# A change to a kernel

A Trainium2 kernel in raw Bass. Each change is traced through the code before it is run; then its result is given, and at the end why.

## The inputs

From the reference program:

~~~python
D_MODEL = 1024
BATCH = 1
SEQ = 1024
DEPTH = 1
D_CONV_A = D_MODEL
D_CONV_B = D_MODEL
K_SHORT = 3
K_CONF = 31
D_IN = 3 * D_CONV_A + 2 * D_CONV_B + 2 * D_MODEL
N_GROUPS = 4
EXPERTS_PER_GROUP = 8
N_EXPERTS = N_GROUPS * EXPERTS_PER_GROUP
TOP_K = 2
D_EXPERT = D_MODEL // 2
BLOCK_ROWS = 128
RMS_EPS = 1e-6
LN_EPS = 1e-5
kernel_name = "hybrid_shortconv_conformer_hmoe_block"
_drawn_inputs = setup_inputs
def setup_inputs(seed: int = 0) -> dict:
    key = jax.random.key(seed)
    ks = jax.random.split(key, 24)
    D, L = D_MODEL, DEPTH
    def nrm(k, shape, scale):
        return jax.random.normal(k, shape, jnp.float32) * scale
    return {
        "x": nrm(ks[0], (BATCH, SEQ, D), 1.0),
        "c": nrm(ks[1], (BATCH, D), 1.0),
        "w_ada": nrm(ks[2], (L, D, 6 * D), 0.5 * D ** -0.5),
        "b_ada": nrm(ks[3], (L, 6 * D), 0.02),
        "g_norm1": 1.0 + nrm(ks[4], (L, D), 0.05),
        "w_in": nrm(ks[5], (L, D, D_IN), D ** -0.5),
        "conv_a": nrm(ks[6], (L, K_SHORT, D_CONV_A), K_SHORT ** -0.5),
        "w_a_out": nrm(ks[7], (L, D_CONV_A, D), D_CONV_A ** -0.5),
        "conv_b": nrm(ks[8], (L, K_CONF, D_CONV_B), K_CONF ** -0.5),
        "b_conv_b": nrm(ks[9], (L, D_CONV_B), 0.02),
        "ln_conv_g": 1.0 + nrm(ks[10], (L, D_CONV_B), 0.05),
        "ln_conv_b": nrm(ks[11], (L, D_CONV_B), 0.02),
        "w_b_out": nrm(ks[12], (L, D_CONV_B, D), D_CONV_B ** -0.5),
        "w_o": nrm(ks[13], (L, D, D), D ** -0.5),
        "g_norm2": 1.0 + nrm(ks[14], (L, D), 0.05),
        "w_router_g": nrm(ks[15], (L, D, N_GROUPS), D ** -0.5),
        "b_router_g": nrm(ks[16], (L, N_GROUPS), 0.01),
        "w_router_e": nrm(ks[17], (L, D, N_EXPERTS), D ** -0.5),
        "b_router_e": nrm(ks[18], (L, N_EXPERTS), 0.01),
        "w_gate": nrm(ks[19], (L, N_EXPERTS, D, D_EXPERT), D ** -0.5),
        "w_up": nrm(ks[20], (L, N_EXPERTS, D, D_EXPERT), D ** -0.5),
        "w_down": nrm(ks[21], (L, N_EXPERTS, D_EXPERT, D), D_EXPERT ** -0.5),
        "g_final": 1.0 + nrm(ks[22], (D,), 0.05),
    }
def setup_inputs(seed=0):
    import zlib
    import numpy as np
    out = dict(_drawn_inputs(seed))
    spreads = {}
    factors = {'b_conv_b': 8.0,
     'ln_conv_g': 6.513,
     'ln_conv_b': 8.0,
     'g_norm2': 3.245,
     'b_router_g': 8.0,
     'b_router_e': 6.962}
    for name, (base, spread) in spreads.items():
        noise = np.random.default_rng([zlib.crc32(name.encode()), seed]).standard_normal(out[name].shape)
        drawn = base * np.exp(spread * noise) if base else spread * noise
        out[name] = __import__('jax').numpy.asarray(drawn.astype(out[name].dtype))
    for name, factor in factors.items():
        out[name] = (out[name] * factor).astype(out[name].dtype)
    return out
~~~

## The kernel

This version passes the check below. Parts that the changes do not touch are left out, as marked.

~~~python
from contextlib import ExitStack
import numpy as np
import concourse.bass as bass
from concourse import mybir
F32 = mybir.dt.float32
F32R = mybir.dt.float32r
I32 = mybir.dt.int32
ALU = mybir.AluOpType
ACT = mybir.ActivationFunctionType
AX_X = mybir.AxisListType.X
P = 128
RMS_EPS = 1e-6
# ... lines 13 to 21 left out
PS_SLOT = [0, 1, 2, 3, 0, 1, 2]
ROW_CONV_A, ROW_BIAS_B, ROW_LN_G, ROW_LN_B, ROW_G1, ROW_SH, ROW_SC, ROW_C = 31, 34, 35, 36, 37, 38, 39, 40
N_ROWS = 41
# ... lines 25 to 29 left out
CREDIT_DOWN = 2
def slab_turn(n):
    j = n - 8 * NK
    slot = j % 3
    before = [8 * NK - 4, 8 * NK - 1, 8 * NK - 2][j] if j < 3 else n - 3
    return slot, 8 * W_PER_ROUND[slot] + j // 3, before
def encoder_block(nc, x, c, w_ada, b_ada, g_norm1, w_in, conv_a, w_a_out, conv_b, b_conv_b, ln_g, ln_b,
                  w_b_out, w_o, g_norm2, w_rg, b_rg, w_re, b_re, w_gate, w_up, w_down, g_final, out):
    S, D = x.shape
    KT = D // P
    NT = S // P
    H = S // 2
    KB, KA = conv_b.shape[0], conv_a.shape[0]
    PAD_B, PAD_A = KB // 2, KA // 2
    NG = w_rg.shape[1]
    NE = w_re.shape[1]
    EPG = NE // NG
    F = w_gate.shape[2]
    FT = F // P
    PAIRS = 2 * S
    NBLK = PAIRS // P + NE
    NR = NG + NE
    assert D == S == 1024 and KT == 8 and NT == 8 and F == 512 and NBLK % 2 == 0
    with ExitStack() as ctx:
        base = (nc.sbuf_base + 63) // 64 * 64
        def at(name, offset, shape, dtype):
            return nc.alloc_sbuf_tensor_at(name, shape, dtype, offset=base + offset)
        T4 = 4 * D
        oA, oAl, oB, oBl = 0, 8 * T4, 16 * T4, 24 * T4
        oW = 32 * T4
        oS = oW + 9 * T4
        oR = oS + 4 * T4
        oM = oR + 4 * T4
# ... lines 63 to 84 left out
        rows = at("rows", oR, [P, 4, D], F32)
        GT1, SH2, A2, GT2 = range(4)
        top = [oM]
        def small(name, shape, dtype=F32):
# ... lines 89 to 96 left out
        ident = small("ident", [P, P])
        ones = small("ones", [P, P])
# ... lines 99 to 103 left out
        sig_c = small("sig_c", [P, KT])
        ss = small("ss", [P, NT])
        rstd = small("rstd", [P, NT])
        msq, root, newt = small("msq", [P, NT]), small("root", [P, NT]), small("newton", [P, NT])
        assert base + top[0] <= nc.sbuf_usable_end, (base + top[0], nc.sbuf_usable_end)
        junk3 = at("junk3", oW, [P, D], F32)
        h2 = at("h2", oW + T4, [P, 2, D], F32)
        w_r = at("w_r", oW + 3 * T4, [P, KT, NR], F32)
        b_r = at("b_r", oW + 3 * T4 + 2048, [P, NR], F32)
        logits = at("logits", oW + 3 * T4 + 4096, [P, NT, NR], F32)
        tri = at("tri", oW + 3 * T4 + 8192, [P, P], F32)
        onesr = ones
        ro = [oW + 3 * T4 + 8192 + 512]
        def rt(name, shape, dtype=F32):
# ... lines 118 to 124 stand in the diff
        thr = rt("thr", [P, NT])
        blk_no = rt("blk_no", [P, NBLK])
        gsm = rt("gsm", [P, 8, NT])
        oh_g = rt("oh_g", [P, NT, NG])
        tg = rt("tg", [P, NT, NG])
        te = rt("te", [P, NT, EPG])
        le = rt("le", [P, NT, EPG])
        oh_k = rt("oh_k", [P, 2, NT, EPG])
        big = rt("big", [P, NT, NE])
# ... lines 134 to 153 stand in the diff
        C8 = 2 * D
        e_raw = at("e_raw", 0, [P, NCH, C8], F32)
# ... lines 156 to 176 stand in the diff
        d_a = dram("d_short", [D, S])
        d_g = [dram("d_gate_a", [D, S]), dram("d_gate_b", [D, S])]
# ... lines 179 to 186 stand in the diff
        s_rows_in, s_g2_in, s_wr_in = sem("bias_rows_in"), sem("gfin_in"), sem("router_in")
        st_full = [sem(f"stream_full{i}") for i in range(4)]
        st_free = [sem(f"stream_free{i}") for i in range(4)]
# ... lines 190 to 205 left out
        s_ohi, s_olo = sem("wo_hi"), sem("wo_lo")
        pe_o, s_x1, s_ss3, s_r3, s_h2 = sem("pe_o"), sem("x1_ready"), sem("ssq3"), sem("rstd3"), sem("h2_ready")
        sp_x1, sp_h2, s_h2T, s_h2Tc, s_lg, s_lgev = (sem("x1_spilled"), sem("h2_spilled"), sem("h2T_ps"), sem("h2T_sb"),
# ... lines 209 to 215 stand in the diff
        s_xz, xg_full = sem("xg_zeroed"), [sem("xg_full0"), sem("xg_full1")]
        t_done, xThi, xTlo = sem("xT_done"), sem("xT_hi_done"), sem("xT_lo_done")
# ... lines 218 to 225 stand in the diff
        s_msq, s_root = sem("mean_square"), sem("root")
        s_lnv, s_lnr = sem("ln_var"), sem("ln_root")
        block = ctx.enter_context(nc.Block())
# ... lines 229 to 238 left out
        def load_tile(sp, m, src):
            if m >= 4:
                sp.wait_ge(st_free[m % 4], m // 4)
            sp.dma_start(tile(m), src).then_inc(st_full[m % 4], 16)
# ... lines 243 to 253 left out
        def _(sp):
            def held(s, value):
                sp.wait_ge(s, value)
                sp.sem_inc(sp_step, 1)
# ... lines 258 to 277 left out
            def load_slab(n):
                slot, _, before = slab_turn(n)
# ... lines 280 to 298 left out
            load_tile(sp, M_G2, g_norm2.partition_broadcast(P).rearrange("p a n -> p (a n)"))
            for k in range(KT):
                load_tile(sp, M_WO + k, w_o[k * P:(k + 1) * P, :])
            for i in range(NT):
                load_tile(sp, M_XR + i, x[i * P:(i + 1) * P, :])
                if i == 0:
                    sp.wait_ge(pe_slab, n0 + 2 * KT + CREDIT_SLAB)
                    sp.dma_start(w_r[:, :, 0:NG], w_rg.rearrange("(k p) n -> p k n", p=P)).then_inc(s_wr_in, 16)
# ... lines 307 to 346 stand in the diff
            g = nc.gpsimd
            steps = [0]
            def step(ins):
                steps[0] += 1
                ins.then_inc(s_fill, 1)
                pool.wait_ge(s_fill, steps[0])
            def held(s, value):
                pool.wait_ge(s, value)
                pool.sem_inc(p_step, 1)
            g.memset(ones[:], 1.0)
            g.memset(mean_w[:], 1.0 / D)
            step(g.memset(ident[:], 0.0))
            step(g.affine_select(out=ident[:], in_=ident[:], compare_op=ALU.not_equal, fill=1.0, base=0,
                                 pattern=[[-1, P]], channel_multiplier=1))
            g.memset(rows[:], 0.0).then_inc(s_const, 1)
            pool.wait_ge(s_const, 1)
            pool.wait_ge(s_cols, 2)
            with pool.Fori(0, KT) as ch:
                held(dve_evac, ch * 3 + (3 + CREDIT_DVE_EVAC))
                pool.dma_start(d_a[bass.ds(ch * P, P), :], conv_acc_a[:]).then_inc(sp_a, 16)
                for q in range(2):
                    held(act_evac, ch * 4 + (3 + q + CREDIT_ACT_EVAC))
                    pool.dma_start(d_g[q][bass.ds(ch * P, P), :], gate_st[:, q, :]).then_inc(sp_g[q], 16)
                for spilled, free in ((sp_a, a_free), (sp_g[0], g_free[0]), (sp_g[1], g_free[1])):
                    pool.wait_ge(spilled, ch * 16 + 16)
                    pool.sem_inc(free, 1)
            for j in range(KT):
# ... lines 374 to 376 left out
                pool.sem_inc(st_free[(M_GA + j) % 4], 1)
            pool.wait_ge(pe_slab, NK * KT + 2 * KT + CREDIT_SLAB)
            pool.wait_ge(w_lo_done, NK * KT + 2 * KT + CREDIT_SLAB)
            step(g.affine_select(out=tri[:], in_=ones[:], compare_op=ALU.is_gt, fill=0.0, base=0,
                                 pattern=[[1, P]], channel_multiplier=-1))
# ... lines 382 to 387 stand in the diff
            for i in range(NT):
                pool.wait_ge(s_x1, i + 1)
                pool.dma_start(d_x1[i * P:(i + 1) * P, :], tile(M_XR + i)).then_inc(sp_x1, 16)
                pool.wait_ge(s_h2, i + 1)
                pool.dma_start(d_h2[i * P:(i + 1) * P, :], h2[:, i % 2, :]).then_inc(sp_h2, 16)
                pool.wait_ge(sp_x1, 16 * (i + 1))
# ... lines 394 to 417 stand in the diff
            n_blk = pool.value_load(tab[0:1, NBLK:NBLK + 1], min_val=1, max_val=NBLK - 1)
            gather(0, 0, 1)
            gather(1, 1, 2)
            with pool.Fori(0, NBLK // 2) as pair:
                for s in range(2):
                    with pool.If(pair * 2 + s < n_blk):
# ... lines 424 to 434 stand in the diff
        @block.scalar
        def _(act):
# ... lines 437 to 441 left out
            a.activation(sig_c[:], cols[:, :, ROW_C], ACT.Sigmoid).then_inc(s_sigc, 1)
            for i in range(NT):
                wait_tile(act, M_X + i)
                a.activation(junk0[:], tile(M_X + i), ACT.Square, accum_out=ss[:, i:i + 1]).then_inc(s_ssq, 1)
                take_root(0, i)
                act.wait_ge(s_rstd, i + 1)
                a.activation(xn[:, i, :], tile(M_X + i), ACT.Copy, scale=rstd[:, i:i + 1]).then_inc(s_xn, 1)
                act.wait_ge(s_xn, i + 1)
                act.sem_inc(st_free[(M_X + i) % 4], 1)
            act.sem_inc(act_evac, CREDIT_ACT_EVAC)
# ... lines 452 to 517 left out
            for j in range(KT):
# ... lines 519 to 525 left out
                if j == 3:
                    act.wait_ge(s_bc, 4)
                    a.copy(rows[:, GT2, :], ps[:, 3, :]).then_inc(s_bcev, 1)
            for k in range(KT):
                wait_tile(act, M_WO + k)
                act.wait_ge(pe_slab, n0 + 2 * KT + CREDIT_SLAB)
                a.copy(B_hi[:, k, :], tile(M_WO + k)).then_inc(s_ohi, 1)
            def h2_copy(i):
# ... lines 534 to 536 left out
                a.copy(s2[:], ps[:, 2, :]).then_inc(s_h2Tc, 1)
            for i in range(NT):
                act.wait_ge(s_x1, i + 1)
                a.activation(junk3[:], tile(M_XR + i), ACT.Square, accum_out=ss[:, i:i + 1]).then_inc(s_ss3, 1)
# ... lines 541 to 543 left out
            h2_copy(NT - 1)
            act.wait_ge(s_e, 1)
# ... lines 546 to 567 stand in the diff
                        b = pair * 2 + s
                        for q in range(2):
                            act.wait_ge(e_full[4 + q], b * 16 + 16)
                            act.wait_ge(d_used, b * 2 + (q - 1 + CREDIT_DOWN))
                            a.copy(e_hi[:, 4 + q, :], e_raw[:, 4 + q, :]).then_inc(d_hi, 1)
                        act.wait_ge(gu0, b + 1)
                        a.activation(sg[:, 0, :], ps[:, 0, 0:F // 2], ACT.Sigmoid).then_inc(sgd, 1)
                        gu_split(0, b * 32 + 64, b * 4 + 1)
                        act.wait_ge(ht_ps, b * 2 + 1)
                        a.copy(hT_hi[:, 0:2, :], ps[:, 3, 0:2 * P]).then_inc(ht_hi, 1)
                        act.wait_ge(gu_used, b * 4 + 4)
                        a.activation(sg[:, 1, :], ps[:, 0, F:F + F // 2], ACT.Sigmoid).then_inc(sgd, 1)
                        gu_split(1, b * 32 + 64, b * 4 + 2)
                        act.wait_ge(ht_ps, b * 2 + 2)
                        a.copy(hT_hi[:, 2:4, :], ps[:, 3, 4 * P:6 * P]).then_inc(ht_hi, 1)
                        gu_split(2, b * 32 + 64, b * 4 + 3)
                        x_hi(1 - s, b + 3)
# ... lines 585 to 596 stand in the diff
            v = nc.vector
            steps = [0]
            def step(ins):
                steps[0] += 1
                ins.then_inc(dv, 1)
                dve.wait_ge(dv, steps[0])
            def held(s, value):
                dve.wait_ge(s, value)
                dve.sem_inc(dve_held, 1)
# ... lines 606 to 610 left out
            def rms(stage, i):
                n = stage * NT + i + 1
                m, r, t = msq[:, i:i + 1], rstd[:, i:i + 1], newt[:, i:i + 1]
                v.tensor_scalar(m, ss[:, i:i + 1], 1.0 / D, RMS_EPS, ALU.mult, ALU.add).then_inc(s_msq, 1)
# ... lines 615 to 802 left out
            for i in range(NT):
# ... lines 804 to 806 left out
                dve.sem_inc(ev2, 1)
                wait_tile(dve, M_XR + i)
                v.tensor_tensor(xt, s1[:], xt, ALU.add).then_inc(s_x1, 1)
# ... lines 810 to 813 left out
                if i >= 2:
                    dve.wait_ge(h2_free, i - 1)
                    dve.wait_ge(s_h2T, i - 1)
                hh = h2[:, i % 2, :]
                step(v.scalar_tensor_tensor(hh, xt, rstd[:, i:i + 1], rows[:, A2, :], ALU.mult, ALU.mult))
                v.tensor_tensor(hh, hh, rows[:, SH2, :], ALU.add).then_inc(s_h2, 1)
            logits_evac(NT - 2)
            logits_evac(NT - 1)
            dve.wait_ge(s_lgev, NT)
# ... lines 823 to 837 stand in the diff
            dve.sem_inc(s_e, 1)
            dve.wait_ge(s_exp, 1)
            step(v.tensor_reduce(row(1), tg[:], AX_X, ALU.add))
            step(v.reciprocal(row(1), row(1)))
            one_hot(oh_g[:], lg, row(0), iota_g[:], NG, tg[:])
            b4 = big[:].rearrange("p i (g e) -> p i g e", g=NG)
            step(v.tensor_tensor(b4, lexp.rearrange("p i (g e) -> p i g e", g=NG), bc(oh_g[:].unsqueeze(3), [P, NT, NG, EPG]), ALU.mult))
# ... lines 845 to 852 stand in the diff
            step(v.tensor_tensor(row(4), row(4), row(3), ALU.subtract))
# ... lines 854 to 861 stand in the diff
            dve.sem_inc(s_mask, 1)
            dve.wait_ge(s_exp, 2)
            step(v.tensor_scalar(row(6), row(5), 1.0, None, ALU.add))
            step(v.reciprocal(row(6), row(6)))
# ... lines 866 to 895 stand in the diff
                dve.wait_ge(gu_hi, value)
                v.tensor_tensor(e_lo[:, q, :], e_raw[:, q, :], e_hi[:, q, :].bitcast(F32), ALU.subtract).then_inc(gu_lo, 1)
            def x_lo(slot, value):
                dve.wait_ge(xThi, value)
                v.tensor_tensor(xT_lo[:, slot, :], ps[:, 1, :], xT_hi[:, slot, :].bitcast(F32), ALU.subtract).then_inc(xTlo, 1)
# ... lines 901 to 906 left out
            def h_lo(half, value):
                dve.wait_ge(ht_hi, value)
# ... lines 909 to 917 stand in the diff
                        b = pair * 2 + s
                        for q in range(2):
                            dve.wait_ge(d_hi, b * 2 + (q + 1))
                            v.tensor_tensor(e_lo[:, 4 + q, :], e_raw[:, 4 + q, :], e_hi[:, 4 + q, :].bitcast(F32),
                                            ALU.subtract).then_inc(d_lo, 1)
                        hidden(0, b * 2 + 1, b * 2 + 1, hd0)
                        h_lo(0, b * 2 + 1)
                        gu_split(0, b * 4 + 5)
                        hidden(1, b * 2 + 2, b * 2 + 2, hd1)
                        gu_split(1, b * 4 + 6)
                        h_lo(1, b * 2 + 2)
# ... lines 929 to 951 stand in the diff
            def three(dst, st_hi, st_lo, mv_hi, mv_lo, first, last):
                t.matmul(dst, st_hi, mv_hi, start=first, stop=False)
                t.matmul(dst, st_hi, mv_lo, start=False, stop=False)
                return t.matmul(dst, st_lo, mv_hi, start=False, stop=last)
            pe.wait_ge(s_fill, 2)
            pe.wait_ge(s_par, 16 * 8)
            for k in range(KT):
                last = t.transpose(ps[:, 2, k * N_ROWS:(k + 1) * N_ROWS], prow[0:N_ROWS, k * P:(k + 1) * P], ident[0:N_ROWS, 0:N_ROWS])
            last.then_inc(s_parT, 1)
            for i in range(NT):
# ... lines 962 to 964 left out
                for k in range(KT):
                    last = t.transpose(ps[:, i % 2, k * P:(k + 1) * P], xn[:, i, k * P:(k + 1) * P], ident[:])
                last.then_inc(s_xT, 1)
            pe.wait_ge(s_macc, 1)
            pe.wait_ge(s_const, 1)
            for q in range(2):
                for k in range(KT):
                    last = t.matmul(ps[:, 3, q * KT + k:q * KT + k + 1], macc1[:, q, k * P:(k + 1) * P], ones[:, 0:1], start=True, stop=True)
            last.then_inc(s_modc, 1)
            pe.sem_inc(pe_slab, CREDIT_SLAB)
            def slab_product(slot, dst, k_ready=None):
                for k in range(KT):
                    if k_ready is not None:
                        pe.wait_ge(k_ready, k + 1)
                    for h in range(2):
                        cols_h = slice(h * H, (h + 1) * H)
                        last = three(dst[:, cols_h], w_hi[:, slot, k * P:(k + 1) * P], w_lo[:, slot, k * P:(k + 1) * P],
# ... lines 982 to 1038 left out
            def h2_transpose(i):
# ... lines 1040 to 1044 left out
                for k in range(KT):
                    last = t.transpose(ps[:, 2, k * P:(k + 1) * P], h2[:, i % 2, k * P:(k + 1) * P], ident[:])
                last.then_inc(s_h2T, 1)
            def router(i):
# ... lines 1049 to 1054 left out
                for k in range(KT):
                    last = t.matmul(ps[:, 3, 0:NR], s2[:, k * P:(k + 1) * P], w_r[:, k, :], start=(k == 0), stop=(k == KT - 1))
                last.then_inc(s_lg, 1)
            pe.wait_ge(s_mlo, KT)
            for i in range(NT):
                pe.wait_ge(ev2, KT - 1 + i)
                for k in range(KT):
                    if i == 0:
                        pe.wait_ge(s_olo, k + 1)
                    for h in range(2):
                        ch_ = slice(h * H, (h + 1) * H)
                        last = three(ps[:, i % 2, ch_], A_hi[:, k, i * P:(i + 1) * P], A_lo[:, k, i * P:(i + 1) * P],
                                     B_hi[:, k, ch_], B_lo[:, k, ch_], k == 0, k == KT - 1)
                last.then_inc(pe_o, 1)
# ... lines 1069 to 1073 left out
            h2_transpose(NT - 1)
            router(NT - 1)
            pe.wait_ge(s_mask, 1)
# ... lines 1077 to 1083 stand in the diff
            def rows_transpose(slot):
                for k in range(KT):
                    last = t.transpose(ps[:, 1, k * P:(k + 1) * P], xg[:, slot, k * P:(k + 1) * P], ident[:])
                last.then_inc(t_done, 1)
            def hidden_transpose(half):
                for f in range(2):
                    last = t.transpose(ps[:, 3, half * 4 * P + f * P:half * 4 * P + (f + 1) * P], hid[:, half, f * P:(f + 1) * P], ident[:])
                last.then_inc(ht_ps, 1)
            def gate_up(half, slot, b):
                dst = ps[:, 0, half * F:(half + 1) * F].rearrange("p (w n) -> p w n", w=2)
                for q in range(4):
                    if half == 0:
                        pe.wait_ge(gu_lo, b * 4 + (q + 1))
                    for kk in range(2):
# ... lines 1098 to 1100 left out
                        last = three(dst, xT_hi[:, slot, k * P:(k + 1) * P], xT_lo[:, slot, k * P:(k + 1) * P],
# ... lines 1102 to 1145 left out
def kernel(**inputs):
# ... lines 1147 to 1160 left out
    S, D = arrays["in_x_dram"].shape
# ... lines 1162 to 1165 left out
~~~

## The check

Each version is built for the chip and then run in the instruction-level simulator with its race detector on. The run must end, and the outputs must be finite and agree with the reference within bounds. A version can fail by a data race, a semaphore race, a deadlock, NaN or inf, wrong values, a read of memory that it has not written, or a refusal by the build. The simulator fills memory that was never written with NaN and refuses most reads of bytes that still belong to an earlier tile.

## Change 1, to the kernel above

~~~diff
--- before.py
+++ after.py
@@ -118,7 +118,7 @@
             n = int(np.prod(shape[1:])) * 4
             t = at(name, ro[0], shape, dtype)
             ro[0] += (n + 31) // 32 * 32
-            assert ro[0] <= oS
+            assert ro[0] <= oS + T4
             return t
         iota_g = rt("iota_g", [P, NT, NG])
         iota_e = rt("iota_e", [P, NT, EPG])
@@ -134,20 +134,30 @@
         e_k = rt("e_k", [P, 2, NT, NE])
         mask = rt("mask", [P, NT, NE])
         cum = rt("cum", [P, NT + 1, NE])
-        nb_e = rt("nb_e", [P, NE])
-        pend = rt("pend", [P, 2, NE])
+        cnt_e = rt("cnt_e", [NE, 1])
+        cmp_nb = rt("cmp_nb", [NE, NT])
+        nb_e = rt("nb_e", [NE, 1])
+        nb_b = rt("nb_b", [NE, P])
+        tri_i = rt("tri_i", [P, P])
+        pend_e = rt("pend_e", [NE, 1])
+        cmp_b = rt("cmp_b", [NE, NBLK + 1])
         posf = rt("posf", [P, 2, NT])
-        cmp_nb = rt("cmp_nb", [P, NE, NT])
-        cmp_b = rt("cmp_b", [1, NBLK, NE])
+        blk_i = rt("blk_i", [P, 2, NT], I32)
+        blkf = rt("blkf", [P, 2, NT])
+        rowf = rt("rowf", [P, 2, NT])
+        tok1 = rt("tok1", [P, NT])
+        inv_b = rt("inv_b", [P, 2, NT, 2, NBLK])
+        oh_r = at("oh_r", oW, [P, 2, NT, P], F32)
+        iota_r = rt("iota_r", [P, P])
+        no_row = rt("no_row", [P, NBLK])
         tab = at("tab", oM, [1, 64], I32)
         posi = at("posi", oM + 256, [P, 2, NT], I32)
-        pair_id = at("pair_id", oM + 512, [P, NT, 2, 2], I32)
         w_tok = at("w_tok", oM + 768, [P, 2, NT], F32)
-        tabf = at("tabf", oM + 1024, [1, 64], F32)
-        idx_all = at("idx_all", oM + 1280, [P, NBLK + 2, 2], I32)
-        fill = at("fill", oM + 2048, [P, (NBLK + 2) * 2], I32)
+        idx_all = at("idx_all", oM + 1280, [P, NBLK + 2], I32)
+        w_all = at("w_all", oM + 1536, [P, NBLK], F32)
         g_idx = at("g_idx", oM + 2560, [P, 2], I32)
         s_idx = at("s_idx", oM + 2592, [P, 2], I32)
+        w_blk = at("w_blk", oM + 2624, [P, 2], F32)
         hT_hi = at("hT_hi", oM + 4224, [P, FT, P], F32R)
         hT_lo = at("hT_lo", oM + 4224 + 2048, [P, FT, P], F32R)
         NCH = 6
@@ -156,21 +166,16 @@
         e_hi = at("e_hi", NCH * 4 * C8, [P, NCH, C8], F32R)
         e_lo = at("e_lo", 2 * NCH * 4 * C8, [P, NCH, C8], F32R)
         oX = 3 * NCH * 4 * C8
-        xg = at("xg", oX, [P, 2, D], F32)
-        xT_hi = at("xT_hi", oX + 2 * T4, [P, 2, KT * P], F32R)
-        xT_lo = at("xT_lo", oX + 4 * T4, [P, 2, KT * P], F32R)
-        y_sb = at("y_sb", oX + 6 * T4, [P, 2, D], F32)
+        xT_hi = at("xT_hi", oX, [P, 2, KT * P], F32R)
+        xT_lo = at("xT_lo", oX + 2 * T4, [P, 2, KT * P], F32R)
+        y_sb = at("y_sb", oX + 4 * T4, [P, 2, D], F32)
+        xg = at("xg", oX + 6 * T4, [P, 2, D], F32)
         sg = at("sg", oX + 8 * T4, [P, 2, F // 2], F32)
         hid = at("hid", oX + 8 * T4 + 2048, [P, 2, F // 2], F32)
         assert oX + 8 * T4 + 4096 <= oR
-        NF = 3
-        f_y = [at("f_y0", 4 * 4 * C8, [P, 2, D], F32), at("f_y1", 5 * 4 * C8, [P, 2, D], F32),
-               at("f_y2", (NCH + 4) * 4 * C8, [P, 2, D], F32)]
-        f_x = at("f_x", (NCH + 5) * 4 * C8, [P, 2, D], F32)
-        f_x2 = at("f_x2", (2 * NCH + 4) * 4 * C8, [P, D], F32)
-        f_t = at("f_t", (2 * NCH + 4) * 4 * C8 + T4, [P, D], F32)
-        f_o = at("f_o", (2 * NCH + 5) * 4 * C8, [P, 2, D], F32)
-        f_xs = [f_x[:, 0, :], f_x[:, 1, :], f_x2[:]]
+        f_x = [at("f_x0", 4 * 4 * C8, [P, 4, D], F32), at("f_x1", (NCH + 4) * 4 * C8, [P, 4, D], F32)]
+        f_o = at("f_o", (2 * NCH + 4) * 4 * C8, [P, 4, D], F32)
+        f_junk = at("f_junk", oX, [P, D], F32)
         ps = ctx.enter_context(nc.psum_tensor("ps", [P, 4, S], F32))
         def dram(name, shape, dtype=F32):
             return nc.dram_tensor(name, shape, dtype, kind="Internal").ap()
@@ -179,8 +184,6 @@
         d_ma = dram("d_ma", [D, S])
         d_x1 = dram("d_x1", [S, D])
         d_h2 = dram("d_h2", [S, D])
-        d_y = dram("d_y", [PAIRS, D])
-        d_pos = dram("d_pos", [(NBLK + 2) * P, 2], I32)
         def sem(name):
             return ctx.enter_context(nc.semaphore(name))
         s_par, s_const, s_fill = sem("params_in"), sem("const_ready"), sem("const_steps")
@@ -209,7 +212,8 @@
                                                      sem("logits_ps"), sem("logits_sb"))
         s_exp, s_mask, s_rank, s_tab, s_pos = sem("exp_ready"), sem("mask_ready"), sem("rank_ps"), sem("tab_ready"), sem("pos_ready")
         s_e = sem("exp_in")
-        s_posd, s_tabin, s_dfill = sem("pos_stored"), sem("idx_in"), sem("pos_table_filled")
+        s_nb, s_start, s_pend, s_cmp, s_tabp = sem("blocks_ready"), sem("starts_ps"), sem("ends_ps"), sem("ends_cmp"), sem("tab_ps")
+        s_ohr, s_inv, s_w, s_yw = sem("one_hot_rows"), sem("inverse_ps"), sem("w_blk_ready"), sem("y_weighted")
         e_full = [sem(f"expert_full{i}") for i in range(NCH)]
         gu_hi, gu_lo, gu_used = sem("gu_hi"), sem("gu_lo"), sem("gu_used")
         d_hi, d_lo, d_used = sem("down_hi"), sem("down_lo"), sem("down_used")
@@ -218,8 +222,8 @@
         gu0, sgd, hd0, hd1, a_h = sem("gu0_done"), sem("sg_done"), sem("hid0_done"), sem("hid1_done"), sem("hid_half")
         ht_ps, ht_hi, ht_lo = sem("hT_ps"), sem("hT_hi_done"), sem("hT_lo_done")
         y_ev, y_st, h2_free, p_step, p_copy, moe_done = sem("y_evac"), sem("y_stored"), sem("h2_free"), sem("pool_step"), sem("pool_copy"), sem("moe_done")
-        f_full, f_free = [sem(f"f_full{i}") for i in range(NF)], sem("f_free")
-        f_s0, f_x2s, f_ssq, f_r, f_out, f_st = (sem("f_scaled"), sem("f_x2"), sem("f_ssq"), sem("f_rstd"), sem("f_out"), sem("f_stored"))
+        f_full = [sem(f"f_full{i}") for i in range(NT)]
+        f_ssq, f_out, f_st = sem("f_ssq"), sem("f_out"), sem("f_stored")
         a_free, g_free, y_free = sem("short_free"), [sem("gate_a_free"), sem("gate_b_free")], sem("y_free")
         dve_held, act_held, pe_held = sem("dve_held"), sem("act_held"), sem("pe_held")
         sp_step = sem("sync_step")
@@ -307,40 +311,43 @@
                     sp.dma_start(w_r[:, :, NG:NR], w_re.rearrange("(k p) n -> p k n", p=P)).then_inc(s_wr_in, 16)
                     sp.dma_start(b_r[:, 0:NG], b_rg.partition_broadcast(P).rearrange("p a n -> p (a n)")).then_inc(s_wr_in, 16)
                     sp.dma_start(b_r[:, NG:NR], b_re.partition_broadcast(P).rearrange("p a n -> p (a n)")).then_inc(s_wr_in, 16)
-            sp.wait_ge(s_tab, 1)
-            def load_gu(blk, q, e):
+            def load_gu(q, e):
                 for part, w in ((0, w_gate), (1, w_up)):
                     dst = e_raw[:, q, :].rearrange("p (k w n) -> p k w n", k=2, w=2)[:, :, part, :]
                     src = w[bass.ds(e, 1), 2 * q * P:2 * (q + 1) * P, :].rearrange("a (k p) n -> p (a k) n", p=P)
                     sp.dma_start(dst, src).then_inc(e_full[q], 16)
+            def load_down(q, e):
+                src = w_down[bass.ds(e, 1), 2 * q * P:2 * (q + 1) * P, :].rearrange("a (k p) n -> p (a k) n", p=P)
+                sp.dma_start(e_raw[:, 4 + q, :].rearrange("p (k n) -> p k n", k=2), src).then_inc(e_full[4 + q], 16)
+            sp.wait_ge(pe_o, NT)
+            for q in range(4):
+                load_gu(q, 0)
+            for q in range(2):
+                load_down(q, 0)
+            sp.wait_ge(s_tab, 1)
             n_blk = sp.value_load(tab[0:1, NBLK:NBLK + 1], min_val=1, max_val=NBLK - 1)
-            e0 = sp.value_load(tab[0:1, 0:1], min_val=0, max_val=NE - 1)
-            for q in range(4):
-                load_gu(0, q, e0)
             with sp.Fori(0, NBLK) as b:
                 with sp.If(b < n_blk):
-                    e = sp.value_load(tab[0:1, bass.ds(b, 1)], min_val=0, max_val=NE - 1)
-                    for q in range(2):
-                        held(d_lo, b * 2 + (q - 1 + CREDIT_DOWN))
-                        src = w_down[bass.ds(e, 1), 2 * q * P:2 * (q + 1) * P, :].rearrange("a (k p) n -> p (a k) n", p=P)
-                        sp.dma_start(e_raw[:, 4 + q, :].rearrange("p (k n) -> p k n", k=2), src).then_inc(e_full[4 + q], 16)
-                    e_next = sp.value_load(tab[0:1, bass.ds(b + 1, 1)], min_val=0, max_val=NE - 1)
-                    for q in range(4):
-                        held(gu_lo, b * 4 + (q + 1))
-                        load_gu(b + 1, q, e_next)
+                    with sp.If(b + 1 < n_blk):
+                        e_next = sp.value_load(tab[0:1, bass.ds(b + 1, 1)], min_val=0, max_val=NE - 1)
+                        for q in range(4):
+                            held(gu_lo, b * 4 + (q + 1))
+                            load_gu(q, e_next)
+                        for q in range(2):
+                            held(d_lo, b * 2 + (q + 1 + CREDIT_DOWN))
+                            load_down(q, e_next)
+                    with sp.If(n_blk < b + 2):
+                        for q in range(4):
+                            sp.wait_ge(gu_lo, b * 4 + (q + 1))
+                            sp.sem_inc(e_full[q], 32)
             sp.wait_ge(moe_done, 1)
-            sp.dma_start(rows[:, SH2, :], g_final.partition_broadcast(P).rearrange("p a n -> p (a n)")).then_inc(s_g2_in, 16)
-            for i in range(NT):
-                if i >= NF:
-                    sp.wait_ge(f_free, i - NF + 1)
-                y_rows = d_y[2 * i * P:2 * (i + 1) * P, :].rearrange("(p k) n -> p k n", k=2)
-                sp.dma_start(f_y[i % NF][:], y_rows).then_inc(f_full[i % NF], 16)
-                sp.dma_start(f_xs[i % NF], d_x1[i * P:(i + 1) * P, :]).then_inc(f_full[i % NF], 16)
-                if i >= 1:
-                    sp.wait_ge(f_out, i)
-                    sp.dma_start(out[(i - 1) * P:i * P, :], f_o[:, (i - 1) % 2, :]).then_inc(f_st, 16)
-            sp.wait_ge(f_out, NT)
-            sp.dma_start(out[(NT - 1) * P:NT * P, :], f_o[:, (NT - 1) % 2, :]).then_inc(f_st, 16)
+            for i in range(NT):
+                sp.dma_start(f_x[i // 4][:, i % 4, :], d_x1[i * P:(i + 1) * P, :]).then_inc(f_full[i], 16)
+                if i == 0:
+                    sp.dma_start(rows[:, SH2, :], g_final.partition_broadcast(P).rearrange("p a n -> p (a n)")).then_inc(s_g2_in, 16)
+            for i in range(NT):
+                sp.wait_ge(f_out, i + 1)
+                sp.dma_start(out[i * P:(i + 1) * P, :], f_o[:, i % 4, :]).then_inc(f_st, 16)
             sp.wait_ge(f_st, 16 * NT)
         @block.gpsimd
         def _(pool):
@@ -382,6 +389,10 @@
             g.iota(iota_g[:], pattern=[[0, NT], [1, NG]], base=0, channel_multiplier=0, allow_small_or_imprecise_dtypes=True)
             g.iota(iota_e[:], pattern=[[0, NT], [1, EPG]], base=0, channel_multiplier=0, allow_small_or_imprecise_dtypes=True)
             g.iota(thr[:], pattern=[[P, NT]], base=0, channel_multiplier=0, allow_small_or_imprecise_dtypes=True)
+            step(g.affine_select(out=tri_i[:], in_=ones[:], compare_op=ALU.is_ge, fill=0.0, base=0,
+                                 pattern=[[1, P]], channel_multiplier=-1))
+            g.iota(iota_r[:], pattern=[[1, P]], base=0, channel_multiplier=0, allow_small_or_imprecise_dtypes=True)
+            g.iota(tok1[:], pattern=[[P, NT]], base=1, channel_multiplier=1, allow_small_or_imprecise_dtypes=True)
             g.iota(blk_no[:], pattern=[[1, NBLK]], base=0, channel_multiplier=0, allow_small_or_imprecise_dtypes=True)
             step(g.memset(cum[:, 0, :], 0.0))
             pool.sem_inc(s_const, 1)
@@ -394,24 +405,11 @@
                 pool.sem_inc(st_free[(M_XR + i) % 4], 1)
                 pool.wait_ge(sp_h2, 16 * (i + 1))
                 pool.sem_inc(h2_free, 1)
-            for k in range(2):
-                g.iota(pair_id[:, :, k, 0:1], pattern=[[P, NT]], base=0, channel_multiplier=1)
-                g.iota(pair_id[:, :, k, 1:2], pattern=[[2 * P, NT]], base=k, channel_multiplier=2)
-            step(g.memset(fill[:], 4 * PAIRS))
-            pool.dma_start(d_pos.rearrange("(p b) t -> p (b t)", p=P), fill[:]).then_inc(s_dfill, 16)
+            step(g.memset(xg[:], 0.0))
+            step(g.memset(idx_all[:, NBLK:], 2 * PAIRS))
             pool.wait_ge(s_pos, 1)
-            step(g.memset(xg[:], 0.0))
-            pool.wait_ge(s_dfill, 16)
-            for k in range(2):
-                for i in range(NT):
-                    g.indirect_dma_start(d_pos, bass.IndirectOffsetOnAxis(ap=posi[:, k, i:i + 1], axis=0),
-                                         pair_id[:, i, k, :], None, bounds_check=NBLK * P - 1,
-                                         oob_is_err=False).then_inc(s_posd, 16)
-            pool.wait_ge(s_posd, 16 * PAIRS // P)
-            pool.dma_start(idx_all[:], d_pos.rearrange("(b p) t -> p b t", p=P)).then_inc(s_tabin, 16)
-            pool.wait_ge(s_tabin, 16)
             def gather(slot, blk, copies):
-                g.tensor_copy(g_idx[:, slot:slot + 1], idx_all[:, bass.ds(blk, 1), 0:1].rearrange("p a t -> p (a t)")).then_inc(p_copy, 1)
+                g.tensor_copy(g_idx[:, slot:slot + 1], idx_all[:, bass.ds(blk, 1)]).then_inc(p_copy, 1)
                 held(p_copy, copies)
                 g.indirect_dma_start(xg[:, slot, :], None, d_h2, bass.IndirectOffsetOnAxis(ap=g_idx[:, slot:slot + 1], axis=0),
                                      bounds_check=S - 1, oob_is_err=False).then_inc(xg_full[slot], 16)
@@ -424,11 +422,14 @@
                         b = pair * 2 + s
                         held(t_done, b + 2)
                         gather(s, b + 2, b * 2 + 3)
-                        g.tensor_copy(s_idx[:, s:s + 1], idx_all[:, bass.ds(b, 1), 1:2].rearrange("p a t -> p (a t)")).then_inc(p_copy, 1)
+                        g.tensor_copy(s_idx[:, s:s + 1], idx_all[:, bass.ds(b, 1)]).then_inc(p_copy, 1)
                         held(p_copy, b * 2 + 4)
-                        held(y_ev, b + 2)
-                        g.indirect_dma_start(d_y, bass.IndirectOffsetOnAxis(ap=s_idx[:, s:s + 1], axis=0), y_sb[:, s, :], None,
-                                             bounds_check=PAIRS - 1, oob_is_err=False).then_inc(y_st, 16)
+                        g.tensor_copy(w_blk[:, s:s + 1], w_all[:, bass.ds(b, 1)]).then_inc(s_w, 1)
+                        pool.wait_ge(y_ev, b + 2)
+                        g.tensor_tensor(y_sb[:, s, :], y_sb[:, s, :], rows[:, GT2, :], ALU.mult).then_inc(s_yw, 1)
+                        held(s_yw, b + 1)
+                        g.indirect_dma_start(d_x1, bass.IndirectOffsetOnAxis(ap=s_idx[:, s:s + 1], axis=0), y_sb[:, s, :], None,
+                                             bounds_check=S - 1, oob_is_err=False, compute_op=ALU.add).then_inc(y_st, 16)
                         pool.wait_ge(y_st, b * 16 + 16)
                         pool.sem_inc(y_free, 1)
             pool.sem_inc(moe_done, 1)
@@ -546,22 +547,21 @@
             a.activation(tg[:], tg[:], ACT.Exp).then_inc(s_exp, 1)
             act.wait_ge(s_e, 2)
             a.activation(gsm[:, 5, :], gsm[:, 4, :], ACT.Exp).then_inc(s_exp, 1)
-            a.activation(sig_c[0:1, 0:1], ones[0:1, 0:1], ACT.Sigmoid)
             act.sem_inc(y_ev, 1)
             act.sem_inc(y_free, CREDIT_STORE)
-            act.wait_ge(s_tab, 1)
             def gu_split(q, full, before):
                 act.wait_ge(e_full[q], full)
                 if before is not None:
                     act.wait_ge(gu_used, before)
                 a.copy(e_hi[:, q, :], e_raw[:, q, :]).then_inc(gu_hi, 1)
+            for q in range(4):
+                gu_split(q, 32, None)
+            act.wait_ge(s_tab, 1)
             def x_hi(slot, value):
                 act.wait_ge(t_done, value)
                 a.copy(xT_hi[:, slot, :], ps[:, 1, :]).then_inc(xThi, 1)
             n_blk = act.value_load(tab[0:1, NBLK:NBLK + 1], min_val=1, max_val=NBLK - 1)
             x_hi(0, 2)
-            for q in range(4):
-                gu_split(q, 32, None)
             with act.Fori(0, NBLK // 2) as pair:
                 for s in range(2):
                     with act.If(pair * 2 + s < n_blk):
@@ -585,12 +585,11 @@
                         gu_split(3, b * 32 + 64, b * 4 + 4)
                         act.wait_ge(d_used, b * 2 + (2 + CREDIT_DOWN))
                         act.wait_ge(y_free, b + (CREDIT_STORE - 1))
-                        a.copy(y_sb[:, s, :], ps[:, 2, :]).then_inc(y_ev, 1)
-            for i in range(NT):
-                act.wait_ge(f_full[i % NF], 32 * (i // NF + 1))
-                a.activation(f_y[i % NF][:, 0, :], f_y[i % NF][:, 0, :], ACT.Copy, scale=w_tok[:, 0, i:i + 1]).then_inc(f_s0, 1)
-                act.wait_ge(f_x2s, i + 1)
-                a.activation(f_y[i % NF][:, 0, :], f_t[:], ACT.Square, accum_out=ss[:, i:i + 1]).then_inc(f_ssq, 1)
+                        act.wait_ge(s_w, b + 1)
+                        a.activation(y_sb[:, s, :], ps[:, 2, :], ACT.Copy, scale=w_blk[:, s:s + 1]).then_inc(y_ev, 1)
+            for i in range(NT):
+                act.wait_ge(f_full[i], 16)
+                a.activation(f_junk[:], f_x[i // 4][:, i % 4, :], ACT.Square, accum_out=ss[:, i:i + 1]).then_inc(f_ssq, 1)
                 take_root(2, i)
         @block.vector
         def _(dve):
@@ -823,15 +822,15 @@
             dve.wait_ge(s_const, 2)
             def bc(ap, shape):
                 return ap.to_broadcast(shape)
+            FAR = 1.0e3
             def row(r):
                 return gsm[:, r, :]
             def one_hot(dst, values, best, iota, width, tmp):
                 shape = [P, NT, width]
                 step(v.tensor_tensor(tmp, values, bc(best.unsqueeze(2), shape), ALU.is_equal))
-                step(v.scalar_tensor_tensor(tmp, tmp, -1.0e3, iota, ALU.mult, ALU.add))
+                step(v.scalar_tensor_tensor(tmp, tmp, -FAR, iota, ALU.mult, ALU.add))
                 step(v.tensor_reduce(row(2), tmp, AX_X, ALU.min))
-                step(v.tensor_scalar(row(2), row(2), 1.0e3, None, ALU.add))
-                step(v.tensor_tensor(dst, iota, bc(row(2).unsqueeze(2), shape), ALU.is_equal))
+                step(v.tensor_tensor(dst, tmp, bc(row(2).unsqueeze(2), shape), ALU.is_equal))
             lg, lexp = logits[:, :, 0:NG], logits[:, :, NG:NR]
             step(v.tensor_reduce(row(0), lg, AX_X, ALU.max))
             step(v.tensor_tensor(tg[:], lg, bc(row(0).unsqueeze(2), [P, NT, NG]), ALU.subtract))
@@ -845,8 +844,6 @@
             step(v.tensor_reduce(le[:], big[:].rearrange("p i (g e) -> p i e g", g=NG), AX_X, ALU.add))
             step(v.tensor_reduce(row(3), le[:], AX_X, ALU.max))
             one_hot(oh_k[:, 0], le[:], row(3), iota_e[:], EPG, te[:])
-            step(v.tensor_scalar(te[:], oh_k[:, 0], -1.0, 1.0, ALU.mult, ALU.add))
-            step(v.tensor_tensor(le[:], le[:], te[:], ALU.mult))
             step(v.scalar_tensor_tensor(le[:], oh_k[:, 0], NEG, le[:], ALU.mult, ALU.add))
             step(v.tensor_reduce(row(4), le[:], AX_X, ALU.max))
             one_hot(oh_k[:, 1], le[:], row(4), iota_e[:], EPG, te[:])
@@ -854,8 +851,7 @@
             dve.sem_inc(s_e, 1)
             for k in range(2):
                 e4 = e_k[:, k].rearrange("p i (g e) -> p i g e", g=NG)
-                step(v.tensor_copy(e4, bc(oh_g[:].unsqueeze(3), [P, NT, NG, EPG])))
-                step(v.tensor_tensor(e4, e4, bc(oh_k[:, k].unsqueeze(2), [P, NT, NG, EPG]), ALU.mult))
+                step(v.tensor_tensor(e4, bc(oh_g[:].unsqueeze(3), [P, NT, NG, EPG]), bc(oh_k[:, k].unsqueeze(2), [P, NT, NG, EPG]), ALU.mult))
             step(v.tensor_tensor(mask[:], e_k[:, 0], e_k[:, 1], ALU.add))
             for i in range(NT):
                 step(v.tensor_tensor(cum[:, i + 1, :], cum[:, i, :], mask[:, i, :], ALU.add))
@@ -866,30 +862,43 @@
             step(v.tensor_tensor(w_tok[:, 0, :], row(6), row(1), ALU.mult))
             step(v.tensor_tensor(w_tok[:, 1, :], w_tok[:, 0, :], row(5), ALU.mult))
             dve.wait_ge(s_rank, 1)
-            cnt = ps[:, 0, H:H + NE]
-            step(v.tensor_copy(nb_e[:], cnt))
-            step(v.tensor_tensor(cmp_nb[:], bc(nb_e[:].unsqueeze(2), [P, NE, NT]), bc(thr[:].unsqueeze(1), [P, NE, NT]), ALU.is_gt))
+            step(v.tensor_tensor(cnt_e[:], ps[0:NE, 1, 0:1], ident[0:NE, 0:1], ALU.max))
+            step(v.tensor_scalar(cmp_nb[:], thr[0:NE, :], cnt_e[:, 0:1], None, ALU.is_lt))
             step(v.tensor_reduce(nb_e[:], cmp_nb[:], AX_X, ALU.add))
-            step(v.tensor_copy(pend[:, 0, :], nb_e[:]))
-            cur, shift = 0, 1
-            while shift < NE:
-                step(v.tensor_copy(pend[:, 1 - cur, 0:shift], pend[:, cur, 0:shift]))
-                step(v.tensor_tensor(pend[:, 1 - cur, shift:], pend[:, cur, shift:], pend[:, cur, 0:NE - shift], ALU.add))
-                cur, shift = 1 - cur, 2 * shift
-            step(v.tensor_tensor(cmp_b[:], bc(pend[0:1, cur, :].unsqueeze(1), [1, NBLK, NE]),
-                                 bc(blk_no[0:1].unsqueeze(2), [1, NBLK, NE]), ALU.is_le))
-            step(v.memset(tabf[:], 0.0))
-            step(v.tensor_reduce(tabf[:, 0:NBLK], cmp_b[:], AX_X, ALU.add))
-            step(v.tensor_scalar(tabf[:, 0:NBLK], tabf[:, 0:NBLK], float(NE - 1), None, ALU.min))
-            step(v.tensor_copy(tabf[:, NBLK:NBLK + 1], pend[0:1, cur, NE - 1:NE]))
-            v.tensor_copy(tab[:], tabf[:]).then_inc(s_tab, 1)
-            step(v.tensor_tensor(nb_e[:], pend[:, cur, :], nb_e[:], ALU.subtract))
-            step(v.scalar_tensor_tensor(mask[:], bc(nb_e[:].unsqueeze(1), [P, NT, NE]), float(P),
+            step(v.tensor_scalar(nb_b[:], ones[0:NE, :], nb_e[:, 0:1], None, ALU.mult))
+            dve.sem_inc(s_nb, 1)
+            dve.wait_ge(s_start, 1)
+            step(v.tensor_copy(cum[:, 0, :], ps[:, 3, 0:NE]))
+            step(v.scalar_tensor_tensor(mask[:], bc(cum[:, 0, :].unsqueeze(1), [P, NT, NE]), float(P),
                                         ps[:, 0, 0:NT * NE].rearrange("p (i e) -> p i e", i=NT), ALU.mult, ALU.add))
             for k in range(2):
                 step(v.tensor_tensor(e_k[:, k], e_k[:, k], mask[:], ALU.mult))
                 step(v.tensor_reduce(posf[:, k, :], e_k[:, k], AX_X, ALU.add))
-            v.tensor_copy(posi[:], posf[:]).then_inc(s_pos, 1)
+            step(v.tensor_copy(posi[:], posf[:]))
+            dve.wait_ge(h2_free, NT)
+            step(v.tensor_scalar(blk_i[:], posi[:], P.bit_length() - 1, None, ALU.arith_shift_right))
+            step(v.tensor_copy(blkf[:], blk_i[:]))
+            step(v.scalar_tensor_tensor(rowf[:], blkf[:], -float(P), posf[:], ALU.mult, ALU.add))
+            for k in range(2):
+                step(v.tensor_tensor(inv_b[:, k, :, 1, :], bc(blk_no[:].unsqueeze(1), [P, NT, NBLK]),
+                                     bc(blkf[:, k, :].unsqueeze(2), [P, NT, NBLK]), ALU.is_equal))
+                step(v.tensor_tensor(inv_b[:, k, :, 0, :], inv_b[:, k, :, 1, :], bc(tok1[:].unsqueeze(2), [P, NT, NBLK]), ALU.mult))
+                step(v.tensor_tensor(inv_b[:, k, :, 1, :], inv_b[:, k, :, 1, :], bc(w_tok[:, k, :].unsqueeze(2), [P, NT, NBLK]), ALU.mult))
+                v.tensor_tensor(oh_r[:, k], bc(iota_r[:].unsqueeze(1), [P, NT, P]), bc(rowf[:, k, :].unsqueeze(2), [P, NT, P]),
+                                ALU.is_equal).then_inc(s_ohr, 1)
+                if k == 0:
+                    dve.wait_ge(s_pend, 1)
+                    step(v.tensor_copy(pend_e[:], ps[0:NE, 3, H:H + 1]))
+                    step(v.tensor_scalar(cmp_b[:, 0:NBLK], blk_no[0:NE, :], pend_e[:, 0:1], None, ALU.is_ge))
+                    step(v.tensor_copy(cmp_b[:, NBLK:NBLK + 1], nb_e[:]))
+                    dve.sem_inc(s_cmp, 1)
+            dve.wait_ge(s_tabp, 1)
+            step(v.tensor_copy(tab[:, NBLK:NBLK + 1], ps[0:1, 1, H + NBLK:H + NBLK + 1]))
+            v.tensor_scalar(tab[:, 0:NBLK], ps[0:1, 1, H:H + NBLK], float(NE - 1), None, ALU.min).then_inc(s_tab, 1)
+            dve.wait_ge(s_inv, 1)
+            step(v.tensor_scalar(no_row[:], ps[:, 2, 0:NBLK], 0.0, 2.0 * PAIRS, ALU.is_equal, ALU.mult))
+            step(v.scalar_tensor_tensor(idx_all[:, 0:NBLK], ps[:, 2, 0:NBLK], -1.0, no_row[:], ALU.add, ALU.add))
+            v.tensor_copy(w_all[:], ps[:, 2, NBLK:2 * NBLK]).then_inc(s_pos, 1)
             for s, n in ((d_lo, CREDIT_DOWN), (ht_lo, CREDIT_DOWN), (hd0, 1), (hd1, 1)):
                 dve.sem_inc(s, n)
             def gu_split(q, value):
@@ -909,9 +918,9 @@
                 v.tensor_tensor(hT_lo[:, 2 * half:2 * half + 2, :], ps[:, 3, half * 4 * P:half * 4 * P + 2 * P],
                                 hT_hi[:, 2 * half:2 * half + 2, :].bitcast(F32), ALU.subtract).then_inc(ht_lo, 1)
             n_blk = dve.value_load(tab[0:1, NBLK:NBLK + 1], min_val=1, max_val=NBLK - 1)
-            x_lo(0, 1)
             for q in range(4):
                 gu_split(q, q + 1)
+            x_lo(0, 1)
             with dve.Fori(0, NBLK // 2) as pair:
                 for s in range(2):
                     with dve.If(pair * 2 + s < n_blk):
@@ -929,23 +938,14 @@
                         x_lo(1 - s, b + 2)
                         gu_split(2, b * 4 + 7)
                         gu_split(3, b * 4 + 8)
-            base_steps = steps[0]
-            for i in range(NT):
-                y, xr = f_y[i % NF], f_xs[i % NF]
-                dve.wait_ge(f_full[i % NF], 32 * (i // NF + 1))
-                dve.wait_ge(f_s0, i + 1)
-                step(v.scalar_tensor_tensor(y[:, 1, :], y[:, 1, :], w_tok[:, 1, i:i + 1], y[:, 0, :], ALU.mult, ALU.add))
-                step(v.tensor_tensor(y[:, 1, :], y[:, 1, :], rows[:, GT2, :], ALU.mult))
-                v.tensor_tensor(f_t[:], y[:, 1, :], xr, ALU.add).then_inc(f_x2s, 1)
-                dve.wait_ge(f_x2s, i + 1)
+            for i in range(NT):
                 dve.wait_ge(f_ssq, i + 1)
-                dve.sem_inc(f_free, 1)
                 step(rms(2, i))
                 dve.wait_ge(s_g2_in, 16)
-                if i >= 2:
-                    dve.wait_ge(f_st, 16 * (i - 1))
-                v.scalar_tensor_tensor(f_o[:, i % 2, :], f_t[:], rstd[:, i:i + 1], rows[:, SH2, :], ALU.mult, ALU.mult).then_inc(f_out, 1)
-                dve.wait_ge(f_out, i + 1)
+                if i >= 4:
+                    dve.wait_ge(f_st, 16 * (i - 3))
+                v.scalar_tensor_tensor(f_o[:, i % 4, :], f_x[i // 4][:, i % 4, :], rstd[:, i:i + 1], rows[:, SH2, :],
+                                       ALU.mult, ALU.mult).then_inc(f_out, 1)
         @block.tensor
         def _(pe):
             t = nc.tensor
@@ -1077,7 +1077,20 @@
             pe.wait_ge(ev2, KT + NT)
             t.matmul(ps[:, 0, 0:NT * NE], tri[:], mask[:].rearrange("p i e -> p (i e)"), start=True, stop=False)
             t.matmul(ps[:, 0, 0:NT * NE], ones[:], cum[:, 0:NT, :].rearrange("p i e -> p (i e)"), start=False, stop=True)
-            t.matmul(ps[:, 0, H:H + NE], ones[:], cum[:, NT, :], start=True, stop=True).then_inc(s_rank, 1)
+            t.matmul(ps[0:NE, 1, 0:1], cum[:, NT, :], ones[:, 0:1], start=True, stop=True).then_inc(s_rank, 1)
+            pe.wait_ge(s_nb, 1)
+            t.matmul(ps[:, 3, 0:NE], nb_b[:], tri[0:NE, 0:NE], start=True, stop=True).then_inc(s_start, 1)
+            t.matmul(ps[0:NE, 3, H:H + 1], tri_i[0:NE, 0:NE], nb_e[:], start=True, stop=True).then_inc(s_pend, 1)
+            def inverse(k):
+                pe.wait_ge(s_ohr, k + 1)
+                for i in range(NT):
+                    last = t.matmul(ps[:, 2, 0:2 * NBLK], oh_r[:, k, i, :], inv_b[:, k, i].rearrange("p c b -> p (c b)"),
+                                    start=(k == 0 and i == 0), stop=(k == 1 and i == NT - 1))
+                return last
+            inverse(0)
+            pe.wait_ge(s_cmp, 1)
+            t.matmul(ps[0:1, 1, H:H + NBLK + 1], ones[0:NE, 0:1], cmp_b[:], start=True, stop=True).then_inc(s_tabp, 1)
+            inverse(1).then_inc(s_inv, 1)
             for s, n in ((t_done, 1), (d_used, CREDIT_DOWN)):
                 pe.sem_inc(s, n)
             pe.wait_ge(s_pos, 1)
~~~

### Trace

1. The diff in order.
 - `rt` limit becomes `oS + T4`; new router tables; `oh_r` at `oW`; `pair_id`, `tabf`, `fill` go; `w_all`, `w_blk` arrive at `oM`.
 - `xT_hi`, `xT_lo`, `y_sb`, `xg` change order from `oX`; `f_x` and `f_o` are re-placed and enlarged, and `f_junk` is new.
 - `d_y`, `d_pos` go. Semaphores `s_nb` … `s_yw` are added, and `f_full` becomes one per tile.
 - SP preloads expert 0, nests two Ifs and rewrites the tail.
 - Pool: three new tables, early `xg` memset, gate multiply, accumulating scatter.
 - ACT: first splits before `s_tab`, scaled `y_sb` copy, short tail.
 - DVE: new `one_hot`, table chain, inverse, tail.
 - PE: count, start, end, inverse and table matmuls.

2. Space of `rt`. With NT=8, NE=32, NBLK=48, the tables through `cum` take 7392 bytes. Adding 32, 32, 32, 512, 512, 32, 224, 64, 64, 64, 64, 32 gives 9024; `inv_b` 6144, `iota_r` 512 and `no_row` 192 give 15904. The start is oW+20992, so the end is oW+36896, 32 bytes past `oS` (oW+36864). The new assert admits it. Only the last 8 floats of `no_row` cross, written after `s_inv`, long after the x1 phase.

3. Overlays, in T4 units: oW=32, oX=36, oS=41, oR=45. `e_raw` 0–12, `e_hi` 12–24, `e_lo` 24–36, `xT_hi` 36–38, `xT_lo` 38–40, `y_sb` 40–42, `xg` 42–44. Does the preload hit live A or B data? `sp.wait_ge(pe_o, NT)` precedes it, and ACT's `e_hi` writes follow `e_full`. `oh_r` 32–34 covers `junk3` and `h2` slot 0; DVE has `h2_free` at NT and `s_lgev` at NT first. `e_lo` 4 reuses `oh_r` only after `s_inv`.

4. `xg` is now zeroed before `s_pos`. Whose bytes are 42–44? The declaration of `oS`'s tenants is left out. Pool has seen `s_x1`, `s_h2` and both spills for all eight tiles, which covers tiles streamed for M_XR; an unseen tenant is not guessed at.

5. `one_hot`: matching entries hold iota−1000, others iota; the minimum is unique and compared with `tmp` itself, exactly one hit. Masking by `NEG*oh + le` needs a large NEG; its value is left out.

6. Counts. `cum[:,NT,:]` against `ones` gives [32,1] in bank 2. The max with `ident[0:NE,0:1]` forces expert 0 to at least 1, so `tab[0]` is 0 and the preload of expert 0 fits. Block total: at most floor((2049+32·127)/128)=47, within `max_val=NBLK - 1`.

7. `tri` keeps column > row, so the start is an exclusive sum; `tri_i` uses is_ge, an inclusive sum. Starts go to bank 6, ends to bank 7, inverse to bank 4, table to bank 3. DVE reads bank 6 while PE may write bank 7: different banks. The inverse group stays open while the table matmul runs, but in another bank, so the zero region named by the Trainium skill's PSUM page is not shared.

8. Could the chain deadlock? PE inverse(0) needs `s_ohr` 1; DVE then waits `s_pend`, already issued by PE; `s_cmp` frees the table matmul; `s_ohr` 2 is issued before DVE's `s_tabp` wait. It runs through.

9. Indices. Position 300: block 300>>7=2, row 44. The inverse yields token+1; minus 1 gives the token. An empty row gives −1+4096=4095, above S−1, skipped. Tail columns 48 and 49 hold 4096. Gather b+2 reaches 49 at most. Whether the shift's immediate is encoded as an integer is builder behaviour, not shown.

10. Scatter-add into `d_x1`: a block belongs to one expert, so a token appears once; the DMA page warns about duplicates and about concurrent accumulates. `pool.wait_ge(y_st, b * 16 + 16)` separates blocks, and the x1 spills were awaited. Empty rows carry weight 0 over zeroed or old finite rows.

11. Weights and credits. Block 0: Pool waits `t_done` 2, sets `w_blk`, `s_w` 1; ACT writes `y_sb`, `y_ev` 2; Pool multiplies, `s_yw` 1, scatters. Block 2 reuses slot 0 after `y_ev` of block 0. `p_copy` 1, 2, then 2b+3, 2b+4 agrees.

12. SP. Block b loads the next expert after `gu_lo` 4b+q+1 and `d_lo` 2b+q+1+CREDIT_DOWN. In the last block `sp.sem_inc(e_full[q], 32)` brings the count to 32b+64, what `gu_split` awaits; the preceding `gu_lo` wait means all DMA increments were consumed. No hang.

13. Tail. `f_x0` is 8–12, `f_x1` 20–24, `f_o` 32–36: expert slots 4 and 5 only, so the trailing splits of slots 0–3 miss them. `f_st` serves several output DMAs in flight, a hazard in the DMA page's account of shared semaphores; the new tail lets four be in flight at a wait of 16. SP issues them in order.

14. `f_junk` at 36 is `xT_hi` slot 0. In the last block ACT does `x_hi(1 - s, b + 3)` and DVE `x_lo(1 - s, b + 2)`. If n_blk is even, s=1 and DVE reads slot 0. ACT's write waits `f_full[0]`, then `moe_done`, `y_st`, `y_ev`; the DVE contribution visible there is `h_lo(1)`, issued before `x_lo`. No printed line orders that read before the write. With odd n_blk the slot is 1 and nothing overlaps. In time, x_lo ends well before the store and reload. PE's loop is left out and could hold the missing wait.

15. Values: y·w·GT2 summed into x1 equals the removed formula, then RMS norm.

16. The arithmetic, counts and banks close. The riskiest new access is ACT's `f_junk` write, ordered in time by `f_full[0]` through `moe_done` but perhaps not against the last `x_lo`, and only for even n_blk. The forecast is a narrow pass, with a data race the likeliest failure.

Verdict before the run: it passes the check (chance of passing: 56 in 100).

### Result

The version failed with a semaphore race.

~~~text
SemaphoreRace: DVE (I-2864) waits for semaphore $232 f_stored >= 16, which can be met by SP (I-595) (incremented it to 16) and also by SP (I-601) (incremented it to 64): on hardware the wait may pass after either.
~~~

## Trying a fix

Step 13 named this hazard and let it pass. In the message, 16 belongs to SP I-595, likely the store of tile 0, and 64 to I-601, likely tile 3's. DVE's wait for `f_stored >= 16` at i=4 needs tile 0's store alone.

~~~diff
--- before.py
+++ after.py
@@ -224,5 +224,5 @@
         y_ev, y_st, h2_free, p_step, p_copy, moe_done = sem("y_evac"), sem("y_stored"), sem("h2_free"), sem("pool_step"), sem("pool_copy"), sem("moe_done")
         f_full = [sem(f"f_full{i}") for i in range(NT)]
-        f_ssq, f_out, f_st = sem("f_ssq"), sem("f_out"), sem("f_stored")
+        f_ssq, f_out = sem("f_ssq"), sem("f_out")
         a_free, g_free, y_free = sem("short_free"), [sem("gate_a_free"), sem("gate_b_free")], sem("y_free")
         dve_held, act_held, pe_held = sem("dve_held"), sem("act_held"), sem("pe_held")
@@ -348,6 +348,7 @@
             for i in range(NT):
                 sp.wait_ge(f_out, i + 1)
-                sp.dma_start(out[i * P:(i + 1) * P, :], f_o[:, i % 4, :]).then_inc(f_st, 16)
-            sp.wait_ge(f_st, 16 * NT)
+                sp.dma_start(out[i * P:(i + 1) * P, :], f_o[:, i % 4, :]).then_inc(f_full[i], 16)
+            for i in range(NT):
+                sp.wait_ge(f_full[i], 32)
         @block.gpsimd
         def _(pool):
@@ -944,5 +945,5 @@
                 dve.wait_ge(s_g2_in, 16)
                 if i >= 4:
-                    dve.wait_ge(f_st, 16 * (i - 3))
+                    dve.wait_ge(f_full[i - 4], 32)
                 v.scalar_tensor_tensor(f_o[:, i % 4, :], f_x[i // 4][:, i % 4, :], rstd[:, i:i + 1], rows[:, SH2, :],
                                        ALU.mult, ALU.mult).then_inc(f_out, 1)
~~~

Each `f_full[i]` takes 16 from its load and 16 from its store. The store follows `f_out`, hence ACT's wait for 16, so 32 proves exactly that store. SP still awaits all eight stores, and no semaphore is added. The open risk is step 14's `f_junk` over `xT_hi` slot 0 when `n_blk` is even, which this fault may have hidden; it keeps the chance moderate. Chance of passing: 66 in 100.

The patched version passed the check.

The pass confirms that a per-tile count clears the reported race; the patched version was not run on a chip. The patch cures the fault: `f_full[i]` can reach 32 only with store i landed. It keeps four slots and the overlap of stores with later tiles, and gives up only the separate `f_stored`. The three hunks were tested together. No race was reported for the `f_junk` write that the forecast feared, which does not prove that write ordered.

## Why change 1 failed

The deciding rule is in the message, and the Trainium skill's DMA page gives it too: a semaphore shared by DMAs in flight can reach a count before the earlier one has landed; the page's advice is one semaphore for each in-flight slot. On a chip, DVE could overwrite `f_o[:, 0, :]` while store 0 still reads it: harm, though not run.

The trace in hindsight. Step 13 reached the right line and dropped it, closing on "SP issues them in order". Issue order is not completion order. The step's count of four stores was right, but it did not ask whether increments of the later stores could meet the wait for 16 before store 0 had landed. Step 16's claim that the counts close is therefore false for `f_st`.

The removed tail waited `16 * (i - 1)` from i = 2, after DVE's wait on `f_full[i % NF]` for the loads of tile i, which SP issued after store i - 2. The new tail issues all its loads before any store, so the old pass proves nothing for the new depth.

Step 16 then named the `f_junk` write as the riskiest new access. The patched version keeps that write and the last `x_lo`, and the check reported no race there; whether an unprinted wait orders the pair is not settled, and no chip run shows it.

Step 2 also has a slip that did not matter: 7392 plus its listed sizes (1664 bytes) gives 9056, not 9024. Its 15904 and the 32 bytes past `oS` are right, as they follow from 9056.

To carry over. When buffer slots are freed through one DMA completion semaphore, look at each reuse wait for increments that it does not mean to count. If such an increment is ordered neither after the wait nor after the increments that the wait counts, and nothing before the wait has already shown the waiting engine that the counted ones have landed, the wait does not identify the slot.
